# A change to a kernel

A Trainium2 kernel in raw Bass. Each change is traced through the code before it is run; then its result is given, and at the end why.

## The inputs

From the reference program:

~~~python
D_MODEL = 1024
BATCH = 1
SEQ = 512
DEPTH = 1
EPS = 1e-6
NEG = -1e30
A_HEADS = 8
A_KV_HEADS = 2
A_HEAD_DIM = 64
WINDOW = 128
BLOCK = 128
N_BUCKETS = 32
MAX_DISTANCE = 128
B_HEADS = 8
Q_LORA = 384
KV_LORA = 256
NOPE_DIM = 64
ROPE_DIM = 32
V_DIM = 64
ROPE_THETA = 10000.0
A_WIDTH = A_HEADS * A_HEAD_DIM
B_WIDTH = B_HEADS * V_DIM
MIX_WIDTH = A_WIDTH + B_WIDTH
IN_SPLITS = (A_WIDTH, A_KV_HEADS * A_HEAD_DIM, A_KV_HEADS * A_HEAD_DIM, Q_LORA, KV_LORA, ROPE_DIM)
IN_WIDTH = sum(IN_SPLITS)
N_EXPERTS = 16
EXPERT_FF = 1024
CAPACITY_FACTOR = 2
GRID_W = 64
CTX_LEN = 256
N_MIXERS = 2
A_HEADS_2 = 4
A_DK = 128
A_DV = 256
N_DIR = 2
CHUNK = 64
D_FF = 2816
A_PROJ = 2 * A_HEADS_2 * A_DK + A_HEADS_2 * A_DV + D_MODEL + 2 * N_DIR * A_HEADS_2
N_A = sum(1 for i in range(DEPTH) if i % N_MIXERS == 0)
N_B = DEPTH - N_A
_drawn_inputs = setup_inputs
def setup_inputs(seed=0):
    out = dict(first_inputs(seed))
    for name, value in second_inputs(seed + 1).items():
        if name != "x":
            out[name + "_2"] = value
    return out
def setup_inputs(seed=0):
    import zlib
    import numpy as np
    out = dict(_drawn_inputs(seed))
    spreads = {}
    factors = {'a_sink': 8.0,
     'b_mod_2': 3.183,
     'g_mix_2': 3.853,
     'g_ffn_2': 5.35,
     'a_head_gain_2': 8.0,
     'f_b_conv_2': 8.0}
    for name, (base, spread) in spreads.items():
        noise = np.random.default_rng([zlib.crc32(name.encode()), seed]).standard_normal(out[name].shape)
        drawn = base * np.exp(spread * noise) if base else spread * noise
        out[name] = __import__('jax').numpy.asarray(drawn.astype(out[name].dtype))
    for name, factor in factors.items():
        out[name] = (out[name] * factor).astype(out[name].dtype)
    return out
~~~

## The kernel

This version passes the check below. Parts that the changes do not touch are left out, as marked.

~~~python
from contextlib import ExitStack
import math
import numpy as np
import concourse.bass as bass
from concourse import mybir
F32 = mybir.dt.float32
F32R = mybir.dt.float32r
ALU = mybir.AluOpType
ACT = mybir.ActivationFunctionType
AX = mybir.AxisListType
P = 128
S = 512
D = 1024
NT = S // P
KD = D // P
HALF = 512
# ... lines 17 to 22 left out
NEXP, CAP, PAIRS = 16, 64, 8
# ... lines 24 to 27 left out
CTXN = 256
NCT = CTXN // P
ALLN = CTXN + S
FF = 2816
# ... lines 32 to 38 stand in the diff
XR = 24576
PERS = 28672
T16 = 33280
Z = 37376
QKV = 43136
SPARE = 51328
WORDS = 53190
SHARED = {
# ... lines 47 to 51 left out
    "pe_moe": "x_pe_posb x_pe_g x_pe_xe x_pe_xT x_pe_aT x_pe_sc x_used",
    "act_moe": "x_sil x_aT x_xe_a x_xT_a x_ye_a x_yhi",
    "dve_moe": "x_selcur x_onehot x_GT x_xe_d x_xT_d x_gcol x_act x_ye_d x_ylo x_add",
# ... lines 55 to 57 left out
    "act_front": "csil xT_h wi_h z_a zsqA zsqC stA_s stC_s zc qT_a kz",
    "act_window": "Ae Aes ptA_a oTa modrow",
# ... lines 60 to 69 left out
    "dve_latent": "qb_d kv_d kr0 krr_t krr qkn qrr_t qk mc gcols sumG gate_row ql_b kl_b negB Brec Bp",
    "dve_router": "x1 rs2h h2 h2T_d h2lo lgx lgm lgs lgr aff topk sel slots pos posT",
# ... lines 72 to 89 left out
    def inc(self, name, key=0, by=1):
        shared = SEM_OF.get(name, name)
        self.count[shared] = self.count.get(shared, 0) + by
        self.here[name, key] = self.count[shared]
        return self.sem(name), by
    def at(self, name, key=0):
        return self.sem(name), self.value(name, key)
# ... lines 97 to 122 left out
def program(nc, I, out, known):
    gate_dram = nc.dram_tensor("gate_rows_dram", (2, D), F32, kind="Internal").ap()
    hc_dram = nc.dram_tensor("ctx_cols_dram", (P, KD * CTXN), F32, kind="Internal").ap()
# ... lines 126 to 128 left out
    with ctx:
        M = Marks(nc, ctx, known)
        inc, at = M.inc, M.at
        base = -(-nc.sbuf_base // 32) * 32
        SB = ctx.enter_context(nc.sbuf_tensor("sb", [P, WORDS], F32))
        def place(name, off, n, dtype):
            return nc.alloc_sbuf_tensor_at(name, [P, n], dtype, offset=base + 4 * off)
        R_LOW = place("r_low", 0, 12288, F32R)
        R_MID = place("r_mid", 12288, 12288, F32R)
        R_TOP = place("r_top", T16, 9728, F32R)
        R_ACT = place("r_act", QKV + 3072, 5120, F32R)
        R_H = place("r_h", QKV, 6144, F32R)
        RAW = place("raw", 0, 12288, F32)
        CONV = place("conv", SPARE, 3 * S, F32)
        PS = ctx.enter_context(nc.psum_tensor("ps", [P, 8 * HALF], F32))
        def sb(off, *shape):
            n = int(np.prod(shape))
            v = SB[:, off:off + n]
            if len(shape) == 2:
                return v.rearrange("p (a b) -> p a b", a=shape[0])
            if len(shape) == 3:
                return v.rearrange("p (a b c) -> p a b c", a=shape[0], b=shape[1])
            return v
        def view(v, *shape):
            return v.rearrange("p (a b) -> p a b", a=shape[0])
        def bank(b, n=HALF):
            return PS[:, b * HALF:b * HALF + n]
        where = [PERS]
        def small(*shape):
            v = sb(where[0], *shape)
# ... lines 159 to 165 stand in the diff
        TABS = where[0]
        tabq, tabk = small(4, 4, 16), small(4, 4, 16)
# ... lines 168 to 174 stand in the diff
        mxA, negA, sumA, esA = small(32), small(32), small(32), small(32)
        negB, sumB = small(32), small(32)
        mc = small(2, 48)
        gs1, gs2, gsc = small(8), small(8), small(8)
        wr = small(KD, 16)
# ... lines 180 to 182 left out
        wg = view(place("gate_weights", where[0], KD * 16, F32)[:, :], KD)
        where[0] += KD * 16
        sm4 = small(8)
        aff = small(NT, 16)
        posT = small(NT, 16)
        tmp64 = small(NT, 16)
        max8 = small(2, 8)
        gcol = small(2)
        relb = small(AH)
# ... lines 192 to 197 stand in the diff
        w_in, w_in_lo, w_in_hi = (view(v[:, 0:KD * 1440], KD) for v in (RAW, R_LOW, R_MID))
        w_qb = sb(W_QB, 3, 768)
        w_kvb = sb(W_KVB, 2, 1024)
# ... lines 201 to 203 left out
        xT_hi = [place(f"r_xhi{k}", T16 + k * S, S, F32R) for k in range(KD)]
        xT_lo = [place(f"r_xlo{k}", QKV + k * S, S, F32R) for k in range(KD)]
        junk = sb(QKV + 7168, D)
        zsq = sb(XR, NT, QKW)
        zqk = sb(Z, NT, QKW)
        zr = sb(Z + NT * QKW, NT, ZR)
        cqT = sb(Z, 5, S)
        qTa = sb(QKV, 4, S)
        kz = sb(QKV + 2048, 2, S)
        bias = sb(QKV + 4096, AH, 384)
# ... lines 214 to 216 left out
        qb = sb(QKV, NT, 768)
        kb = sb(QKV + 3072, NT, 768)
        vb = sb(QKV + 6144, NT, 512)
        pB = [sb(o, S) for o in (SPARE, SPARE + S, SPARE + 2 * S, Z + 4096)]
# ... lines 221 to 223 left out
        qkT_hi, qkT_lo = ([[place(f"r_{part}{j}{h}", o + 1024 * n + 512 * j, S, F32R)[0:BW, :] for j in range(2)]
                           for h, o in enumerate((Z, Z + 2048, RING + 6 * SLOT, RING + 7 * SLOT))] for n, part in enumerate(("bh", "bl")))
# ... lines 226 to 229 left out
        h2 = sb(Z, NT, D)
        h2T = sb(QKV + 4096, 2, KD, P)
        g2row = sb(QKV + 6144, D)
        junk2 = sb(SPARE + 512, D)
        rows16 = sb(Z + 4096, 2, S)
# ... lines 235 to 255 stand in the diff
        qTm = sb(21504, MH, S)
        xc = [sb(SLOT_AT[6], D), sb(SLOT_AT[6] + D, D)]
        hcT = sb(SLOT_AT[7], KD, CTXN)
        vc = sb(SLOT_AT[6], NCT, HALF)
        w_vc = sb(SLOT_AT[10], KD, HALF)
        xn = sb(12288, NT, D)
        cn = sb(QKV + 6144, ALLN)
        Mn = sb(QKV + 6912, 2, S)
        cn_hi = place("r_cnh", QKV + 6912, ALLN, F32R)[0:36, :]
        cn_lo = place("r_cnl", QKV + 6144, ALLN, F32R)[0:36, :]
        ident_r = place("r_id", QKV + 7680, 40, F32R)[0:36, :]
        gates = sb(Z, 5, ALLN)
        osig = sb(Z, NT, D)
        xs = sb(T16, NT, D)
        ym = sb(T16, NT, D)
        cb = [sb(Z + 4096, 2, ALLN), sb(SPARE, 2, ALLN)]
        dw = [sb(o, 2, ALLN) for o in (QKV + 4608, QKV + 1536, QKV + 3072)]
        ptM = sb(QKV, 2, ALLN)
# ... lines 274 to 280 stand in the diff
        conv = view(CONV[:, :], 3, S)
        def b_unit(u):
# ... lines 283 to 297 left out
        hT_lo, hT_x = ([place(f"r_h{n}{k}", T16 + k * S, S, dt)[:, :] for k in range(KD)] for n, dt in (("l", F32R), ("x", F32)))
        hcT_hi = [R_H[:, 4096 + k * CTXN:4096 + (k + 1) * CTXN] for k in range(KD)]
        CTX_AT = 12288 + 11264, T16 + 7936
        hcT_lo = [place(f"r_cl{k}", CTX_AT[k // 4] + k % 4 * CTXN, CTXN, F32R)[:, :] for k in range(KD)]
        hc_half = [place(f"r_cx{i}", CTX_AT[i], 4 * CTXN, F32) for i in range(2)]
        hcT_x = [hc_half[k // 4][:, k % 4 * CTXN:(k % 4 + 1) * CTXN] for k in range(KD)]
# ... lines 304 to 336 left out
        def _(pe):
# ... lines 338 to 356 left out
            pe.transpose(bank(0, 8), vrow[0:8, 0, :], ident[0:8, 0:8]).then_inc(*inc("pe_ln1"))
# ... lines 358 to 375 left out
            for half in range(2):
                if half:
                    pe.wait_ge(*at("vec_in", "last"))
                    pe.transpose(bank(nb("vec2", ("cols2", 0)), P), vrow[:, 1, :], ident).then_inc(*inc("pe_vec2"))
                for k in range(KD):
# ... lines 381 to 385 left out
                    if half == 0 and k == 2:
                        claim(7, ("cols", 0))
                        pe.wait_ge(*at("vec1_in", "last"))
                        pe.transpose(bank(7, P), vrow[:, 0, :], ident).then_inc(*inc("pe_vec"))
# ... lines 390 to 428 left out
            def mod_rows(k):
                for half in range(2):
                    m = 2 * k + half
                    pe.wait_ge(*at(f"w_mod{m % 3}", m))
                    for j2 in range(6):
                        r, j = divmod(6 * half + j2, 4)
                        mm = pe.matmul(PS[32 * j:32 * j + 32, (5 + r) * HALF:(6 + r) * HALF], csil[:, k, :],
                                       w_mod[:, m % 3, j2 * HALF:(j2 + 1) * HALF], start=(k == 0), stop=(k == KD - 1),
                                       skip_group_check=True)
                    mm.then_inc(*inc("pe_mod", m))
            turn[0] = 0
            a_scores(0)
            for r in range(3):
                claim(5 + r, ("modrow", r))
            pe.wait_ge(*at("csil"))
            for b in range(8):
                n, g = divmod(b, 2)
                lo, hi = keys(n)
# ... lines 447 to 454 stand in the diff
                    for kk in range(nk):
                        tr = pe.transpose(bank(x)[:, kk * P:(kk + 1) * P], pA[:, 4 * (b % 2) + i, kk * P:(kk + 1) * P], ident)
# ... lines 457 to 471 left out
            for t in range(NT):
# ... lines 473 to 478 left out
                for c in range(2):
                    x = nb(("kv", t, c), ("kv_" + "ad"[c], t), banks=5)
                    for k in range(2):
# ... lines 482 to 489 stand in the diff
                    pe.wait_ge(*at("modrow", r))
                    for q in range(4):
                        tr = pe.transpose(bank(x)[:, q * P:(q + 1) * P], modrow[:, r, q * P:(q + 1) * P], ident)
# ... lines 493 to 585 left out
            def turn_h2(t):
                for kh in range(2):
                    x = nb(("h2T", t, kh), ("h2T_" + "da"[kh], t), banks=7)
                    pe.wait_ge(*at("h2", (t, kh)))
# ... lines 590 to 639 left out
            def turn_xe(i):
                pe.wait_ge(*at("x_xe_d", i))
                pe.wait_ge(*at("x_xe_a", i))
                for j in range(2):
                    claim(6 + j, ("x_xT_" + "da"[j], i))
                    for q in range(4):
                        c, odd = divmod(4 * j + q, 2)
                        tr = pe.transpose(bank(6 + j)[:, q * P:(q + 1) * P], xe[:, 256 * c + odd:256 * (c + 1):2], ident)
                    tr.then_inc(*inc("x_pe_xT", (i, j)))
            def turn_act(i, e):
                claim(3, ("x_aT", (i, e)))
                pe.wait_ge(*at("x_act", (i, e)))
# ... lines 652 to 654 left out
                tr.then_inc(*inc("x_pe_aT", (i, e)))
# ... lines 656 to 665 left out
            def weights(i, n, b, lhsT, adds=None):
                for ch in range(4):
                    c = 24 * i + 4 * n + ch
                    pe.wait_ge(*at(f"w_slot{c % RINGN}", c))
                    for kk in range(2):
                        k = 2 * ch + kk
                        for hf in range(2):
                            mm = pe.matmul(PS[64 * hf:64 * hf + 64, b * HALF:(b + 1) * HALF], lhsT(k),
                                           ring[c % RINGN][:, kk, hf * HALF:(hf + 1) * HALF],
                                           start=(k == 0), stop=(k == KD - 1), skip_group_check=True)
                    mm.then_inc(*inc("x_used", c))
# ... lines 677 to 685 stand in the diff
                pe.wait_ge(*at("x_xT_d", i))
                pe.wait_ge(*at("x_xT_a", i))
                weights(i, 0, claim(0, ("x_sil", (i, 0))), tokens(0))
                weights(i, 1, claim(1, ("x_act", (i, 0))), tokens(0), adds=0)
# ... lines 690 to 694 left out
                weights(i, 3, claim(0, ("x_act", (i, 1))), tokens(1))
                if i + 1 < PAIRS:
                    gather(i + 1)
                pe.wait_ge(*at("x_aT", (i, 0)))
# ... lines 699 to 702 left out
                pe.wait_ge(*at("x_aT", (i, 1)))
# ... lines 704 to 708 left out
            con = hcT_hi, hcT_lo, CTXN
# ... lines 710 to 730 left out
            def m_bcast(h, d):
                claim(6, ("cb", (h, d)))
                claim(7, ("cb", (h, d)))
                row = ident_r[:, 32 * d + h:32 * d + h + 1].broadcast_to([36, P])
# ... lines 735 to 772 left out
            def m_scores(u):
# ... lines 774 to 778 left out
                pe.matmul(bank(b + 1), qTm[:, h, n * P:(n + 1) * P], kTm[:, h, CTXN:ALLN], start=True, stop=True).then_inc(*inc("pe_Ms", u))
# ... lines 780 to 910 left out
        def _(eng):
            act_ = nc.scalar.activation
            def copy(o, i_, scale=1.0, bias=0.0):
                return act_(o, i_, ACT.Identity, bias=bias, scale=scale)
            v1 = vrow[:, 0, :]
            eng.wait_ge(*at("vrow0"))
            def rows(dst, r, name, n):
                eng.dma_start(dst[r:r + n, :], I[name].rearrange("a (r c) -> (a r) c", c=P)).then_inc(*inc("vec1_in", "last", 16))
            eng.dma_start(v1[C_LN1:C_LN1 + 8, :], I["ln1_g"].rearrange("a (r c) -> (a r) c", c=P)).then_inc(*inc("ln1_in", 0, 16))
# ... lines 920 to 927 left out
            eng.dma_start(v1[C_CC:C_CC + 8, :], I["c_ctx_2"].rearrange("(r c) -> r c", c=P)).then_inc(*inc("vec1_in", "last", 16))
# ... lines 929 to 938 left out
            def w_round(k):
                if k in (0, 1, 2, 4, 6):
                    eng.wait_ge(*at(f"w_in{W_PART.index(k)}"))
# ... lines 942 to 958 left out
            a.then_inc(*inc("csil"))
# ... lines 960 to 1069 left out
            for r in range(3):
                eng.wait_ge(*at("pe_mod", 15))
                copy(modrow[:, r, :], bank(5 + r)).then_inc(*inc("modrow", r))
# ... lines 1073 to 1090 left out
            def h2_evac(t):
# ... lines 1092 to 1095 left out
                copy(h2hi[t][:, :], h2[:, t, :]).then_inc(*inc("h2hi", t))
            for t in range(NT):
                if t == NT - 1:
                    for k in range(KD):
                        eng.wait_ge(*at("pe_hcT", k // 2))
                        o = k % 2 * CTXN
                        act_(hcT[:, k, :], bank(bank_of["hcT", k // 2])[:, o:o + CTXN], ACT.Identity, scale=gsc[:, k:k + 1],
# ... lines 1103 to 1114 left out
                if t == 0:
                    eng.wait_ge(*at("xc_in"))
                    for tt in range(NCT):
                        if tt:
                            eng.wait_ge(*at("ssqc", tt - 1))
                        act_(sb(SLOT_AT[7], D), xc[tt], ACT.Square, accum_out=ssq[:, 12 + tt:13 + tt]).then_inc(*inc("ssqc", tt))
# ... lines 1121 to 1131 left out
                copy(vc[:, tt, :], bank(bank_of["vc", tt])).then_inc(*inc("vc", tt))
            def x_rows(i):
                eng.wait_ge(*at("x_pe_xe", (i, 1)))
# ... lines 1135 to 1141 stand in the diff
                copy(ye[64 * e:64 * e + 64, 0:HALF], PS[0:64, b * HALF:(b + 1) * HALF]).then_inc(*inc("x_ye_a", (i, e)))
            x_rows(0)
            x_cols(0)
            for i in range(PAIRS):
# ... lines 1146 to 1159 stand in the diff
                y_rows(i, 1)
                eng.wait_ge(*at("x_ye_a", (i, 1)))
                eng.wait_ge(*at("x_ye_d", (i, 1)))
# ... lines 1163 to 1186 left out
            eng.wait_ge(*at("hc_in"))
# ... lines 1188 to 1210 left out
            for n, (kind, j) in enumerate(PROJ):
                if n + 2 < len(PROJ):
                    round_proj(n + 2)
                if kind == "k":
                    for h in (2 * j, 2 * j + 1):
                        eng.wait_ge(*at("pe_kl", h))
                        copy(kTm[:, h, CTXN:ALLN], bank(bank_of["kl", h]), scale=MDK ** -0.5).then_inc(*inc("kl", h))
                    for h in (2 * j, 2 * j + 1):
                        eng.wait_ge(*at("pe_kc", h))
                        copy(kTm[:, h, 0:CTXN], bank(bank_of["kc", h], CTXN), scale=MDK ** -0.5).then_inc(*inc("kc", h))
# ... lines 1221 to 1303 left out
            for t in range(NT):
                eng.wait_ge(*at("x2", (1, t)))
                act_(sb(Z + 4096, D), x_res[:, t, :], ACT.Square, accum_out=ssq[:, t:t + 1]).then_inc(*inc("ssq4", t))
# ... lines 1307 to 1335 left out
        def _(eng):
# ... lines 1337 to 1339 left out
            ve.memset(csil, 0.0).then_inc(*inc("csil0"))
# ... lines 1341 to 1358 left out
            for k in range(1, KD):
                w_rest(k)
                if k == 3:
# ... lines 1362 to 1364 left out
                    ve.tensor_tensor(bvec[0:AH, :], bank(6)[0:AH, :], outside[0:AH, :], ALU.add).then_inc(*inc("bvec"))
# ... lines 1366 to 1370 left out
            for t in range(NT):
# ... lines 1372 to 1387 left out
                ve.tensor_reduce(st[:, t, 0:10], zsq[:, t, :].rearrange("p (h d) -> p h d", d=AD), AX.X, ALU.add).then_inc(*inc("stA", t))
                eng.wait_ge(*at("stA", t))
                ve.tensor_scalar(st[:, t, 0:10], st[:, t, 0:10], EPS, None, ALU.add).then_inc(*inc("stA_e", t))
# ... lines 1391 to 1398 left out
                ve.tensor_scalar(st[:, t, 10:13], st[:, t, 10:13], EPS, None, ALU.add).then_inc(*inc("stC_e", t))
# ... lines 1400 to 1410 left out
            def a_soft1(b):
# ... lines 1412 to 1426 left out
                ve.tensor_tensor(esA[:, x], sink[:, 4 * g:4 * g + 4], negA[:, x], ALU.add).then_inc(*inc("esA0", b))
            def sum_a(n):
                eng.wait_ge(*at("sqA", 2 * n + 1))
                ve.tensor_reduce(sumO[:, 0, n * P:(n + 1) * P], sqA[:, n % 2, :, :].rearrange("p k q -> p q k"), AX.X,
                                 ALU.add).then_inc(*inc("sumA", n))
            eng.wait_ge(*at("bias_in"))
            a_soft1(0)
            for b in range(8):
# ... lines 1435 to 1439 left out
                ve.tensor_tensor(esA[:, x], esA[:, x], sumA[:, x], ALU.add).then_inc(*inc("Aden", b))
# ... lines 1441 to 1456 left out
            for t in range(NT):
# ... lines 1458 to 1469 left out
                ve.tensor_reduce(st2[:, 1, t, :], s_[:, 768:1280].rearrange("p (h w) -> p h w", w=NOPE), AX.X, ALU.add).then_inc(*inc("st2r", t))
# ... lines 1471 to 1504 left out
            def sum_b(g):
# ... lines 1506 to 1509 left out
                ve.tensor_tensor(o, o, sqG[:, g % 2, :], ALU.add).then_inc(*inc("sumG", g))
# ... lines 1511 to 1544 left out
            def h2_rest(t):
                eng.wait_ge(*at("pe_h2T", (t, 1)))
                eng.wait_ge(*at("h2hi", t))
# ... lines 1548 to 1553 stand in the diff
                        if part:
                            eng.wait_ge(*at("x1", (t, 0, hf)))
                        eng.wait_ge(*at("pe_wo", (t, part, hf)))
                        ve.scalar_tensor_tensor(o, bank(bank_of["wo", t, part, hf]), rO[:, 4 * part + t:4 * part + t + 1], o,
                                                ALU.mult, ALU.add).then_inc(*inc("x1", (t, part, hf)))
# ... lines 1559 to 1572 left out
                ve.scalar_tensor_tensor(rs[:, c], ssq[:, 5 + 2 * t:6 + 2 * t], 1.0 / D, rs[:, c], ALU.mult, ALU.add).then_inc(*inc("rs2e", t))
# ... lines 1574 to 1576 left out
                for hf in range(2):
                    s_ = slice(hf * HALF, (hf + 1) * HALF)
                    ve.scalar_tensor_tensor(h2[:, t, s_], x_res[:, t, s_], rs[:, c], g2row[:, s_], ALU.mult, ALU.mult).then_inc(*inc("h2", (t, hf)))
# ... lines 1580 to 1586 left out
            ve.tensor_reduce(sm4[:, 4:8], tmp64, AX.X, ALU.add).then_inc(*inc("lgs"))
# ... lines 1588 to 1599 left out
            eng.wait_ge(*at("topk", 2 * (CAP // 8) - 1))
            ve.tensor_scalar(sel, work, 0.0, None, ALU.is_lt).then_inc(*inc("sel"))
            eng.wait_ge(*at("sel"))
            ve.tensor_tensor_scan(scan16, ones[0:16, 0:1].broadcast_to([16, S]), sel, 0.0, ALU.mult, ALU.add).then_inc(*inc("slots"))
# ... lines 1604 to 1608 left out
            def choose(i):
# ... lines 1610 to 1612 left out
                ve.tensor_copy(selcur.rearrange("p (e c) -> p e c", e=2),
                               ident[0:16, 2 * i:2 * i + 2].unsqueeze(2).broadcast_to([16, 2, CAP])).then_inc(*inc("x_selcur", i))
                for e in range(2):
                    a = ve.tensor_tensor(onehot[:, :, e * CAP:(e + 1) * CAP],
                                         posT[:, :, 2 * i + e:2 * i + e + 1].broadcast_to([P, NT, CAP]),
                                         slot_row.unsqueeze(1).broadcast_to([P, NT, CAP]), ALU.is_equal)
                a.then_inc(*inc("x_onehot", i))
            def x_rows(i):
                eng.wait_ge(*at("x_pe_xe", (i, 0)))
                ve.tensor_copy(xe[:, 0:HALF], bank(6)).then_inc(*inc("x_xe_d", i))
                eng.wait_ge(*at("x_pe_g", i))
                for e in range(2):
                    a = ve.tensor_copy(gcol[64 * e:64 * e + 64, i % 2:i % 2 + 1],
                                       PS[64 * e:64 * e + 64, 5 * HALF + 2 * i + e:5 * HALF + 2 * i + e + 1])
# ... lines 1627 to 1638 stand in the diff
                b = 1 + e
                ve.tensor_copy(ye[64 * e:64 * e + 64, HALF:D], PS[64:P, b * HALF:(b + 1) * HALF]).then_inc(*inc("x_ye_d", (i, e)))
            def add_rows(i, n):
# ... lines 1642 to 1644 left out
                ve.tensor_tensor(o, o, bank(scatter_bank(i, n)), ALU.add).then_inc(*inc("x_add", (i, n)))
            choose(0)
            x_rows(0)
            x_cols(0)
            for i in range(PAIRS):
# ... lines 1650 to 1661 left out
                if i + 1 < PAIRS:
                    x_rows(i + 1)
# ... lines 1664 to 1699 left out
            for k in range(KD):
                eng.wait_ge(*at("pe_hT", k))
                ve.tensor_scalar(hT_x[k], bank(bank_of["hT", k]), gs1[:, k:k + 1], mc[:, 0, k:k + 1], ALU.mult, ALU.add).then_inc(*inc("hT", k))
# ... lines 1703 to 1720 left out
            add_gate_bias("gc", 0, CTXN)
# ... lines 1722 to 1728 left out
            ve.tensor_tensor_scan(BC, one_row, LF, 0.0, ALU.mult, ALU.add).then_inc(*inc("bc"))
# ... lines 1730 to 1735 left out
            ve.tensor_tensor(BC, BC, TM, ALU.add).then_inc(*inc("bm"))
            eng.wait_ge(*at("bm"))
            ve.tensor_copy(Mn[0:4, 0, :], TM[0:4, CTXN:ALLN])
            ve.tensor_copy(Mn[0:4, 1, :], BC[0:4, CTXN:ALLN])
            ve.tensor_copy(Mn[32:36, 0, :], gates[32:36, 2, CTXN:ALLN][:, ::-1])
            ve.tensor_copy(Mn[32:36, 1, :], gates[32:36, 3, CTXN:ALLN][:, ::-1]).then_inc(*inc("Mn", "last"))
            ve.tensor_copy(cn[32:36, 0:CTXN], gates[32:36, 4, 0:CTXN][:, ::-1])
            ve.tensor_copy(cn[32:36, CTXN:ALLN], gates[32:36, 4, CTXN:ALLN][:, ::-1]).then_inc(*inc("cn", "last"))
            for n, (kind, j) in enumerate(PROJ):
# ... lines 1745 to 1748 left out
                        eng.wait_ge(*at("pe_ql", h))
                        ve.tensor_copy(qTm[:, h, :], bank(bank_of["ql", h])).then_inc(*inc("ql", h))
                if kind == "v":
# ... lines 1752 to 1763 stand in the diff
                    for d in range(2):
                        a = ve.tensor_scalar(negM[:, :, d, :], cols[:, :, 0, 32 * d:32 * d + 4], -1.0, None, ALU.mult)
# ... lines 1766 to 1768 left out
            def m_weights(u):
# ... lines 1770 to 1775 left out
                L, lo = CTXN + (n + 1) * P, CTXN + n * P
                eng.wait_ge(*at("pe_Ms", u))
                eng.wait_ge(*at("Df", u))
                ve.tensor_tensor_reduce(f[:, 0:L], f[:, 0:L], s_[:, 0:L], 1.0, 0.0, ALU.mult, ALU.add, dM[:, 0:1])
                eng.wait_ge(*at("Db", u))
                ve.tensor_tensor_reduce(w_[:, 0:CTXN], w_[:, 0:CTXN], s_[:, 0:CTXN], 1.0, 0.0, ALU.mult, ALU.add, dM[:, 1:2])
                ve.tensor_tensor_reduce(w_[:, lo:ALLN], w_[:, lo:ALLN], s_[:, lo:ALLN], 1.0, 0.0, ALU.mult, ALU.add, dM[:, 2:3]).then_inc(*inc("Mw", u))
                eng.wait_ge(*at("Mw", u))
                ve.tensor_tensor(dM[:, 1:2], dM[:, 1:2], dM[:, 2:3], ALU.add).then_inc(*inc("Mw1", u))
# ... lines 1785 to 1793 left out
            for u in range(16):
# ... lines 1795 to 1801 left out
                ve.scalar_tensor_tensor(m_[:, lo:lo + P], w_[:, lo:lo + P], r, m_[:, lo:lo + P], ALU.mult, ALU.add).then_inc(*inc("Mp_d", u))
                if u < 14:
                    m_weights(u + 2)
                if u == 14:
                    eng.wait_ge(*at("ym", 11))
                    ve.tensor_scalar(rsv[:, :, 0:3], ssq.rearrange("p (n h) -> p n h", h=MH)[:, :, 0:3], EPS, None, ALU.add).then_inc(*inc("rsAe"))
# ... lines 1808 to 1827 left out
            ve.tensor_scalar(rsv[:, :, 3:4], ssq.rearrange("p (n h) -> p n h", h=MH)[:, :, 3:4], EPS, None, ALU.add).then_inc(*inc("rsMe"))
# ... lines 1829 to 1872 left out
            for k in range(KD):
                eng.wait_ge(*at("pe_hF", k))
                ve.tensor_scalar(hF_x[k], bank(bank_of["hF", k]), gs2[:, k:k + 1], mc[:, 0, 24 + k:25 + k],
                                 ALU.mult, ALU.add).then_inc(*inc("hF_d", k))
# ... lines 1877 to 1881 left out
            for q, (kind, j) in enumerate(PIECES):
                if q + 1 < len(PIECES):
                    rest_of_piece(q + 1)
                for f in (2 * j, 2 * j + 1) if kind == "up" else ():
                    g, c = bank(bank_of["gate", f]), conv[:, f % 3, :]
                    eng.wait_ge(*at("cv1", f))
                    ve.scalar_tensor_tensor(c[:, GRID:S], g[:, 0:S - GRID], col2[:, C_CONV + f:C_CONV + f + 1], c[:, GRID:S],
                                            ALU.mult, ALU.add).then_inc(*inc("cv0", f))
                    eng.wait_ge(*at("cv0", f))
                    ve.scalar_tensor_tensor(c[:, 0:S - GRID], g[:, GRID:S], col2[:, C_CONV + 2 * NF + f:C_CONV + 2 * NF + f + 1],
                                            c[:, 0:S - GRID], ALU.mult, ALU.add).then_inc(*inc("cv", f))
# ... lines 1893 to 1908 left out
        def _(eng):
            eng.memset(vrow.rearrange("p a b -> p (a b)"), 1.0).then_inc(*inc("vrow0"))
            eng.wait_ge(*at("vrow0"))
            v2 = vrow[:, 1, :]
            def rows(dst, r, name, n):
                eng.dma_start(dst[r:r + n, :], I[name].rearrange("a (r c) -> (a r) c", c=P)).then_inc(*inc("vec_in", "last", 16))
            eng.dma_start(v2[C_CONV:C_CONV + 66, :], I["f_w_conv_2"].rearrange("a k (r c) -> (a k r) c", c=P)).then_inc(*inc("vec_in", "last", 16))
            rows(v2, C_BCONV, "f_b_conv_2", NF)
            rows(v2, C_HG, "a_head_gain_2", 8)
            for r, name in ((C_AQ, "a_q_norm_g"), (C_AK, "a_k_norm_g")):
                for e in range(2):
                    eng.dma_start(v2[r:r + 1, 64 * e:64 * e + 64], I[name]).then_inc(*inc("vec_in", "last", 16))
            eng.dma_start(v2[C_BQN:C_BQN + 1, 0:64], I["b_qn_g"]).then_inc(*inc("vec_in", "last", 16))
            eng.dma_start(v2[C_BKN:C_BKN + 1, 0:64], I["b_kn_g"]).then_inc(*inc("vec_in", "last", 16))
            for q in range(4):
                eng.dma_start(v2[C_BG:C_BG + 1, 32 * q:32 * q + 4], I["a_b_gate_2"][:, 4 * q:4 * q + 4]).then_inc(*inc("vec_in", "last", 16))
            eng.dma_start(gq.rearrange("p a b -> p (a b)"), I["b_qr_g"].broadcast_to([P, ROPE])).then_inc(*inc("rope_in", 0, 16))
            eng.dma_start(gk.rearrange("p a b -> p (a b)"), I["b_kr_g"].broadcast_to([P, ROPE])).then_inc(*inc("rope_in", 0, 16))
            eng.dma_start(sink, I["a_sink"].broadcast_to([P, AH])).then_inc(*inc("rope_in", 0, 16))
            eng.wait_ge(*at("hcT", KD - 1))
            eng.dma_start(hc_dram, hcT.rearrange("p k q -> p (k q)")).then_inc(*inc("hc_out", 0, 16))
            eng.wait_ge(*at("vc", NCT - 1))
            eng.dma_start(vc_dram, vc.rearrange("p t f -> p (t f)")).then_inc(*inc("vc_out", 0, 16))
            eng.wait_ge(*at("x_used", NCHUNK - 1))
# ... lines 1933 to 1961 left out
        def _(sp):
            sp.dma_start(SB[:, PERS:PERS + P + CAP + 1 + 128], I["const_a"]).then_inc(*inc("const_in", 0, 16))
            xv = I["x"].rearrange("a (t p) d -> p (a t) d", p=P)
            for t in range(NT):
                sp.dma_start(x_res[:, t, :], xv[:, t, :]).then_inc(*inc(f"x_in{t}", 0, 16))
            wv = I["w_in"].rearrange("a (k p) n -> p (a k) n", p=P)
            for j in range(5):
                k = slice(W_PART[j], W_PART[j + 1])
                sp.dma_start(w_in[:, k, :], wv[:, k, :]).then_inc(*inc(f"w_in{j}", 0, 16))
                if j == 1:
                    sp.dma_start(modrow[0:32, 0:2, :].rearrange("p a b -> p (a b)"), I["const_b"][0:32, :]).then_inc(*inc("hot_in", 0, 16))
                    sp.dma_start(relb[0:32, :], I["rel_bias"]).then_inc(*inc("relb_in", 0, 16))
            sp.wait_ge(*at("bvec_out"))
            sp.dma_start(bias, bass.AP(bvec_dram.tensor, P - 1, [[S - 1, P], [P * S, AH], [1, 384]])).then_inc(*inc("bias_in", 0, 16))
            wm = I["w_mod_2"].rearrange("a (k p) n -> p (a k) n", p=P)
            sp.wait_ge(*at("pe_z", (3, 2)))
            for m in range(16):
                if m == 3:
                    sp.dma_start(w_qb, I["w_qb"].rearrange("a (k p) n -> p (a k) n", p=P)).then_inc(*inc("w_qb", 0, 16))
                    sp.dma_start(w_kvb, I["w_kvb"].rearrange("a (k p) n -> p (a k) n", p=P)).then_inc(*inc("w_kvb", 0, 16))
                    sp.dma_start(wr, I["w_router"].rearrange("a (k p) n -> p (a k) n", p=P)).then_inc(*inc("wr_in", 0, 16))
# ... lines 1983 to 1985 left out
            sp.dma_start(w_o, I["w_o"].rearrange("a (k p) n -> p (a k) n", p=P)).then_inc(*inc("w_o", 0, 16))
            experts = [I[n].rearrange("a e (c p j) f -> (a e) c p (j f)", p=P, j=2) for n in ("w_gate", "w_up", "w_down")]
            def expert_load(c):
                kind, e = EXPERT_ORDER[c % 24 // 4]
                s = c % RINGN
                if c >= RINGN:
# ... lines 1992 to 2020 stand in the diff
            for i in range(2):
                sp.dma_start(hc_half[i][:, :], hc_dram[:, 4 * CTXN * i:4 * CTXN * (i + 1)]).then_inc(*inc("hc_in", 0, 16))
            ow = I["a_w_out_2"].rearrange("a (k p) n -> p (a k) n", p=P)
            uw = I["f_w_up_2"].rearrange("a (k p) n -> p (a k) n", p=P)
            freed = {8: proj_end(11), 9: ("pe_w2", (0, 3)), 10: ("pe_w2", (1, 3))}
            for q in range(3, len(PIECES)):
                freed[8 + q] = piece_end(q - 3)
# ... lines 2028 to 2039 left out
            dwn = I["f_w_down_2"].rearrange("a (f p) n -> p (a f) n", p=P)
            for n, (kind, j) in enumerate(PROJ):
                sp.wait_ge(*(at(*proj_end(n - 3)) if n >= 3 else at("x_used", NCHUNK - 10 + n)))
                if n == 3:
                    for t in range(NCT):
# ... lines 2045 to 2057 stand in the diff
            piece(8)
            sp.wait_ge(*at("pe_Mt", 15))
            sp.wait_ge(*at("pe_Mo", 15))
            sp.wait_ge(*at("Mp_d", 15))
            sp.wait_ge(*at("gate_out"))
            sp.wait_ge(*at("ptM_d", 15))
            for g in range(2):
                sp.dma_start(ga_b[:, g, :], gate_dram[g:g + 1, :].broadcast_to([P, D])).then_inc(*inc("ga_in", 0, 16))
            sp.dma_start(gfin, I["g_final_2"].rearrange("(a n) -> a n", a=1).broadcast_to([P, D])).then_inc(*inc("gfin_in", 0, 16))
# ... lines 2067 to 2074 left out
_INS = ["x", "rel_bias", "ln1_g", "w_in", "a_q_norm_g", "a_k_norm_g", "a_sink", "cq_norm_g", "w_qb", "ckv_norm_g",
        "w_kvb", "b_qn_g", "b_qr_g", "b_kn_g", "b_kr_g", "out_a_g", "out_b_g", "w_o", "ln2_g", "w_router", "w_gate",
        "w_up", "w_down", "c_2", "ctx_2", "c_ctx_2", "w_mod_2", "b_mod_2", "g_mix_2", "g_ffn_2", "a_w_in_2",
# ... lines 2078 to 2091 left out
~~~

## The check

Each version is built for the chip and then run in the instruction-level simulator with its race detector on. The run must end, and the outputs must be finite and agree with the reference within bounds. A version can fail by a data race, a semaphore race, a deadlock, NaN or inf, wrong values, a read of memory that it has not written, or a refusal by the build. The simulator fills memory that was never written with NaN and refuses most reads of bytes that still belong to an earlier tile.

## Change 1, to the kernel above

~~~diff
--- before.py
+++ after.py
@@ -32,7 +32,7 @@
 NF = FF // P
 GRID = 64
 SLOT = 2048
-RINGN = 14
+RINGN = 16
 NCHUNK = 24 * PAIRS
 RING = 0
 W_IN, W_QB, W_KVB, W_O = 0, 11520, 13824, 16384
@@ -159,7 +159,6 @@
             where[0] += int(np.prod(shape))
             return v
         ident, slot_row, slot_col, cosT, sinT = small(P), small(CAP), small(1), small(4, 16), small(4, 16)
-        vrow = small(2, P)
         col1, col2 = small(P), small(P)
         gq, gk = small(2, 16), small(2, 16)
         where[0] += -where[0] % 8
@@ -168,7 +167,6 @@
         sink, nsink = small(AH), small(AH)
         qcolA, qcolB = small(1), small(1)
         ones = small(P)
-        csil = small(KD, 32)
         ssq, rs = small(16), small(16)
         st = small(NT, 13)
         st2 = small(3, NT, 8)
@@ -192,6 +190,8 @@
         where[0] += -where[0] % 8
         MODROW = where[0]
         modrow = small(3, HALF)
+        vrow = small(2, P)
+        csil = small(KD, 32)
         R_MOD = place("r_mod", MODROW, 3 * HALF, F32R)
         assert where[0] <= T16, where[0] - T16
         hot, outside, bvec = modrow[:, 0, :], modrow[:, 1, :], modrow[:, 2, :]
@@ -235,21 +235,21 @@
         scan16, work = rows16[0:16, 0, :], rows16[0:16, 1, :]
         sel = sb(SPARE, S)[0:16, :]
         SLOT_AT = [RING + SLOT * n for n in range(12)] + [T16, T16 + SLOT]
-        ring = [sb(o, 2, D) for o in SLOT_AT]
+        RING_AT = SLOT_AT[10:14] + [MODROW, QKV + 6144] + SLOT_AT[0:10]
+        ring = [sb(o, 2, D) for o in RING_AT]
         posr = place("r_posr", TABS, S, F32R)[0:16, :]
         selcur = place("r_selcur", SELCUR, P, F32R)[0:16, :]
         h2hi = [place(f"r_h2hi{t}", QKV + t * D, D, F32R) for t in range(NT)]
         h2lo = [place(f"r_h2lo{t}", Z + t * D, D, F32R) for t in range(NT)]
-        xeT = sb(Z + 4096, KD, P)
-        act = sb(Z + 5120, S)
+        xeT = sb(Z + 4096, 2, KD, CAP)
         YEHI, YE = QKV + 4096, QKV + 5120
         yehi = place("r_yehi", YEHI, D, F32R)
         yelo = place("r_yelo", YE, D, F32R)
         ye = sb(YE, D)
-        xe = sb(QKV + 6144, D)
-        actT = sb(QKV + 7168, 2, 4, P)
+        xe = place("x_rows", YEHI, D, F32)
+        actT = [sb(Z + 4096, 4, P), sb(Z + 5120, 4, P)]
         GT = place("r_gt", SPARE, S, F32R)
-        sil = sb(SPARE + 512, S)
+        sil = act = sb(SPARE + 512, S)
         onehot = view(place("r_onehot", SPARE + 1024, NT * P, F32R)[:, :], NT)
         vm = sb(12288, 6, D)
         kTm = sb(18432, MH, ALLN)
@@ -274,7 +274,7 @@
         negM, floor = (v.rearrange("p (n d h) -> p n d h", n=NT, d=2) for v in (negA, sumA))
         rM, dM = mxA, sm4
         rsv = rs.rearrange("p (n h) -> p n h", h=MH)
-        bmrow = CONV[:, 0:D].rearrange("p (a b) -> p a b", a=2)
+        bmrow = sb(QKV + 7168, 2, HALF)
         GATE_AT = [(m // 4, m % 4, n) for n, m in enumerate((4, 5, 10, 11))]
         ga_b = sb(QKV, 2, D)
         gfin = sb(QKV + 2048, D)
@@ -447,8 +447,8 @@
                 nk = hi - lo + 1
                 if b < 7:
                     a_scores(b + 1)
-                if b in (1, 2, 4, 5, 6, 7):
-                    mod_rows((1, 2, 4, 5, 6, 7).index(b))
+                if b in (1, 2, 4, 5, 7):
+                    mod_rows((1, 2, 4, 5, 7).index(b))
                 for i in range(4):
                     x = nb(("At", b, i), ("ptA_" + "da"[i % 2], (b, i)), banks=5)
                     pe.wait_ge(*at("Ap", (b, i)))
@@ -482,8 +482,8 @@
                         mm = pe.matmul(bank(x), cqT[:, 3 + k, t * P:(t + 1) * P], w_kvb[:, k, c * HALF:(c + 1) * HALF],
                                        start=(k == 0), stop=(k == 1))
                     mm.then_inc(*inc("pe_kv", (t, c)))
-                if t == 1:
-                    mod_rows(6)
+            for k in range(5, KD - 1):
+                mod_rows(k)
             def turn_mod():
                 for r in range(3):
                     x = nb(("mc", r), ("mc", r))
@@ -677,9 +677,9 @@
                     if adds is not None and i:
                         scatter(i - 1, adds + ch)
             def tokens(e):
-                return lambda k: xeT[:, k, e * CAP:(e + 1) * CAP]
+                return lambda k: xeT[:, e, k, :]
             def hidden(e):
-                return lambda k: actT[:, e, k % 4, CAP * (k // 4):CAP * (k // 4) + CAP]
+                return lambda k: actT[e][:, k % 4, CAP * (k // 4):CAP * (k // 4) + CAP]
             gather(0)
             turn_xe(0)
             for i in range(PAIRS):
@@ -1135,7 +1135,7 @@
                 copy(xe[:, HALF:D], bank(7)).then_inc(*inc("x_xe_a", i))
             def x_cols(i):
                 eng.wait_ge(*at("x_pe_xT", (i, 1)))
-                copy(xeT[:, 4:8, :], bank(7).rearrange("p (k q) -> p k q", k=4)).then_inc(*inc("x_xT_a", i))
+                copy(xeT[:, :, 4:8, :].rearrange("p e k c -> p k e c"), bank(7).rearrange("p (k e c) -> p k e c", k=4, e=2)).then_inc(*inc("x_xT_a", i))
             def y_rows(i, e):
                 eng.wait_ge(*at("x_used", 24 * i + 16 + 4 * e + 3))
                 b = 1 + e
@@ -1146,14 +1146,14 @@
                 for e in range(2):
                     eng.wait_ge(*at("x_used", 24 * i + 8 * e + 3))
                     if i or e:
-                        eng.wait_ge(*at("x_act", (i, 0) if e else (i - 1, 1)))
+                        eng.wait_ge(*at("x_pe_aT", (i, 0) if e else (i - 1, 1)))
                     act_(sil, bank(2 * e), ACT.Silu).then_inc(*inc("x_sil", (i, e)))
                 eng.wait_ge(*at("x_pe_aT", (i, 0)))
-                copy(actT[:, 0, :, :], bank(3).rearrange("p (k q) -> p k q", k=4)).then_inc(*inc("x_aT", (i, 0)))
+                copy(actT[0], bank(3).rearrange("p (k q) -> p k q", k=4)).then_inc(*inc("x_aT", (i, 0)))
                 if i + 1 < PAIRS:
                     x_rows(i + 1)
                 eng.wait_ge(*at("x_pe_aT", (i, 1)))
-                copy(actT[:, 1, :, :], bank(3).rearrange("p (k q) -> p k q", k=4)).then_inc(*inc("x_aT", (i, 1)))
+                copy(actT[1], bank(3).rearrange("p (k q) -> p k q", k=4)).then_inc(*inc("x_aT", (i, 1)))
                 y_rows(i, 0)
                 if i + 1 < PAIRS:
                     x_cols(i + 1)
@@ -1548,6 +1548,12 @@
                 ve.tensor_tensor(h2lo[t][:, :], h2[:, t, :], h2hi[t][:, :].bitcast(F32), ALU.subtract).then_inc(*inc("h2lo", t))
             for t in range(NT):
                 c = slice(4 + t, 5 + t)
+                if t == 2:
+                    eng.wait_ge(*at("bmod_in"))
+                    for r, j4, i in GATE_AT:
+                        row = modrow[32 * j4:32 * j4 + 1, r, :]
+                        a = ve.tensor_tensor(row, row, bmrow[32 * j4:32 * j4 + 1, r - 1, :], ALU.add)
+                    a.then_inc(*inc("gate_row"))
                 for part in range(2):
                     for hf in range(2):
                         o = x_res[:, t, hf * HALF:(hf + 1) * HALF]
@@ -1627,12 +1633,10 @@
                 a.then_inc(*inc("x_gcol", i))
             def x_cols(i):
                 eng.wait_ge(*at("x_pe_xT", (i, 0)))
-                ve.tensor_copy(xeT[:, 0:4, :], bank(6).rearrange("p (k q) -> p k q", k=4)).then_inc(*inc("x_xT_d", i))
+                ve.tensor_copy(xeT[:, :, 0:4, :].rearrange("p e k c -> p k e c"), bank(6).rearrange("p (k e c) -> p k e c", k=4, e=2)).then_inc(*inc("x_xT_d", i))
             def act_rows(i, e):
                 eng.wait_ge(*at("x_used", 24 * i + 8 * e + 7))
                 eng.wait_ge(*at("x_sil", (i, e)))
-                if i or e:
-                    eng.wait_ge(*at("x_pe_aT", (i, 0) if e else (i - 1, 1)))
                 ve.tensor_tensor(act, sil, bank((1, 0)[e]), ALU.mult).then_inc(*inc("x_act", (i, e)))
             def y_rows(i, e):
                 eng.wait_ge(*at("x_used", 24 * i + 16 + 4 * e + 3))
@@ -1752,12 +1756,6 @@
                     for tt in (0, 2, 4)[j < 2:]:
                         eng.wait_ge(*at("pe_v", (j, tt)))
                         ve.tensor_copy(vm[:, tt, j * 256:(j + 1) * 256], bank(bank_of["v", j, tt], 256)).then_inc(*inc("v_d", (j, tt)))
-                if (kind, j) == ("v", 0):
-                    eng.wait_ge(*at("bmod_in"))
-                    for r, j4, i in GATE_AT:
-                        row = modrow[32 * j4:32 * j4 + 1, r, :]
-                        a = ve.tensor_tensor(row, row, bmrow[32 * j4:32 * j4 + 1, r - 1, :], ALU.add)
-                    a.then_inc(*inc("gate_row"))
                 if (kind, j) == ("v", 3):
                     eng.wait_ge(*at("floor"))
                     cols = bank(bank_of["mcol"], 288).rearrange("p (n j r) -> p n j r", j=2, r=36)
@@ -1992,29 +1990,38 @@
                     sp.wait_ge(*at("x_used", c - RINGN))
                 sp.dma_start(ring[s].rearrange("p j f -> p (j f)"), experts["guy".index(kind)][c // 24 * 2 + e, c % 4]).then_inc(*inc(f"w_slot{s}", c, 16))
             sp.wait_ge(*at("pe_mod", 15))
-            for c in range(4):
+            for c in range(6, 10):
                 expert_load(c)
             sp.wait_ge(*at("pe_Bo", 7))
             sp.dma_start(x_res, xv).then_inc(*inc("x_again", 0, 16))
             sp.dma_start(g2row, I["ln2_g"].broadcast_to([P, D])).then_inc(*inc("g2_in", 0, 16))
+            for r, j4, i in GATE_AT:
+                sp.dma_start(bmrow[32 * j4:32 * j4 + 1, r - 1, :], I["b_mod_2"][:, (4 * r + j4) * HALF:(4 * r + j4 + 1) * HALF]).then_inc(*inc("bmod_in", 0, 16))
             sp.wait_ge(*at("pe_on", 1))
             for t in range(NCT):
                 sp.dma_start(xc[t], I["ctx_2"][0, t * P:(t + 1) * P, :]).then_inc(*inc("xc_in", 0, 16))
-            for c in range(4, 6):
+            for c in (10, 11):
                 expert_load(c)
             aw = I["a_w_in_2"].rearrange("a (k p) n -> p (a k) n", p=P)
             sp.wait_ge(*at("pe_wo", (3, 1, 1)))
             sp.dma_start(w_vc, aw[:, :, 1024:1024 + HALF]).then_inc(*inc("w_vc", 0, 16))
             sp.dma_start(wg, I["a_w_in_2"].rearrange("a (k p) n -> p (a k) n", p=P)[:, :, 3072:3088]).then_inc(*inc("wg_in", 0, 16))
-            for c in (8, 9, 12, 13):
+            sp.wait_ge(*at("gate_row"))
+            for r, j4, i in GATE_AT:
+                sp.dma_start(gate_dram[i // 2:i // 2 + 1, (i % 2) * HALF:(i % 2 + 1) * HALF], modrow[32 * j4:32 * j4 + 1, r, :]).then_inc(*inc("gate_out", 0, 16))
+            for c in (14, 15, 2, 3):
                 expert_load(c)
+            sp.wait_ge(*at("gate_out"))
+            expert_load(4)
+            sp.wait_ge(*at("h2", (NT - 1, 1)))
+            expert_load(5)
             sp.wait_ge(*at("hc_out"))
             sp.wait_ge(*at("pe_vc", NCT - 1))
-            expert_load(7)
-            expert_load(10)
-            expert_load(11)
+            expert_load(0)
+            expert_load(1)
+            expert_load(13)
             sp.wait_ge(*at("vc_out"))
-            expert_load(6)
+            expert_load(12)
             for c in range(RINGN, NCHUNK):
                 expert_load(c)
             sp.wait_ge(*at("x_used", NCHUNK - 8))
@@ -2045,13 +2052,6 @@
                         sp.dma_start(vm[:, t, 0:HALF], vc_dram[:, t * HALF:(t + 1) * HALF]).then_inc(*inc("vc_in", 0, 16))
                 lo = {"k": 512, "q": 0, "v": 1024, "o": 2048}[kind] + 256 * j
                 sp.dma_start(view(p_raw(n), KD), aw[:, :, lo:lo + 256]).then_inc(*inc(f"proj{n % 3}", n, 16))
-                if n == 5:
-                    for r, j4, i in GATE_AT:
-                        sp.dma_start(bmrow[32 * j4:32 * j4 + 1, r - 1, :], I["b_mod_2"][:, (4 * r + j4) * HALF:(4 * r + j4 + 1) * HALF]).then_inc(*inc("bmod_in", 0, 16))
-                if n == 9:
-                    sp.wait_ge(*at("gate_row"))
-                    for r, j4, i in GATE_AT:
-                        sp.dma_start(gate_dram[i // 2:i // 2 + 1, (i % 2) * HALF:(i % 2 + 1) * HALF], modrow[32 * j4:32 * j4 + 1, r, :]).then_inc(*inc("gate_out", 0, 16))
             sp.wait_ge(*at(*proj_end(11)))
             for i in range(2):
                 sp.dma_start(view(wo2_raw[i], KD), ow[:, :, i * HALF:(i + 1) * HALF]).then_inc(*inc(f"w2_in{i}", 0, 16))
~~~

### Trace

1. Hunks in order.
 - `RINGN` 14 to 16: `w_slot14` and `w_slot15` appear, and every `c % RINGN` changes.
 - `vrow` (256 words) and `csil` (256) move to just behind `modrow`.
 - `RING_AT` rotates the slots and adds MODROW and QKV+6144.
 - `xeT` becomes [2, KD, CAP]; `act` shares `sil`; `xe` moves onto `yehi`; `actT[0]` goes to Z+4096 and `actT[1]` to Z+5120.
 - `bmrow` moves from CONV to QKV+7168.
 - PE: `mod_rows` 5 and 6 move behind the kv loop; `tokens` and `hidden` are reindexed.
 - ACT: `x_cols`, the wait before `sil`, the `actT` copies.
 - DVE: `gate_row` moves to t == 2 of the x1 loop; `x_cols` changes; two `x_pe_aT` waits go.
 - SP: preload order, `bmod_in`, `gate_out` and new waits; the PROJ copies of these go.

2. Small area. The old and new lists contain the same words; the 256 of `vrow` and the 256 of `csil` are each a multiple of 8, so the `% 8` roundings add what they did. MODROW falls by 512, and `modrow` 1536 + `vrow` 256 + `csil` 256 = 2048 words, exactly one slot. Ring slot 4 ends at the unchanged `where[0]`, which the assert holds at or below T16. The `const_a` load of 128+64+1+128 = 321 words still covers `ident` through `sinT`, as `vrow` came after them. No space problem.

3. Ring order. `SLOT_AT` has 14 entries, so `RING_AT` has 4+2+10 = 16. Index 0,1 = 20480, 22528; 2,3 = T16, T16+2048; 4 = MODROW; 5 = QKV+6144; 6..15 = 0, 2048, ..., 18432. The preloads are 6-9, 10, 11, 14, 15, 2, 3, 4, 5, 0, 1, 13, 12: each of 0..15 once. By address they follow the old waits:
 - 6-9 are 0..8191 after `pe_mod` 15;
 - 10, 11 are 8192..12287 after `pe_on`;
 - 14, 15 are the `w_o` space after `pe_wo`;
 - 0, 1 are `w_vc` after `pe_vc`;
 - 13 is `hcT` after `hc_out`;
 - 12 is `vc` after `vc_out`.

 Steady state: c = 16 waits `x_used` 0, the middle c = 100 waits 84, c = 191 waits 175. Each reload waits for its own slot.

4. Does the tail still free the addresses that PROJ loads reuse? The wait is `at("x_used", NCHUNK - 10 + n)`: 182, 183, 184. Old 182 % 14 = 0 gave address 0. New 182 % 16 = 6 gives `RING_AT[6]` = 0; 183 gives 2048; 184 gives 4096. The chunks still open after 184 are 185..191, indices 9..15, addresses 6144..18432: the same set as old slots 3..9. The rotation preserves the tail.

5. New slot 4. Readers of the old bytes: `csil` ends with `pe_mod` 15; `vrow` with the early transposes; `modrow` with `turn_mod` and the gate DMAs. SP waits `gate_row`, sends the four rows, waits `gate_out` (64 for four DMAs), then runs `expert_load(4)`. The Trainium skill's DMA page says that only the full increment means all data landed; four increments are all awaited here, so no partial count passes.

6. Is `gate_row` early enough to collide with `turn_mod`? `GATE_AT` gives m = 4, 5, 10, 11: (1,0), (1,1), (2,2), (2,3), so `bmrow[.., r - 1, ..]` uses rows 0 and 1. At t == 2 DVE has waited for `pe_wo` (1, 1, 1). `turn_mod` waits for `modrow` on PE; its call is left out, but `mc` is listed in `dve_latent`, ahead of this phase. PE matmuls complete in program order, so those reads precede the add. Both inputs share partition 32*j4, so the quadrants match. The one increment sits on the last of four DVE instructions, and DVE is strict FIFO. `gate_row` stays a DVE member of its shared semaphore.

7. Does the SP/DVE exchange close a cycle? SP issues `bmod_in` right after `pe_Bo` 7, before its waits on `pe_on` and `pe_wo`. DVE at t == 2 needs only that DMA. Then `pe_wo` (3,1,1), `gate_row`, `gate_out` and `h2` follow, with `x_again` and `g2_in` already issued. `w_vc` and `wg` are issued ahead of the new waits. No printed need runs backwards.

8. `bmrow` at QKV+7168..8191 lies in `vb`, whose PV reads end by `pe_Bo` 7, the same guard as `g2row` beside it. Slot 5 covers `g2row` and `bmrow`; its load follows `gate_row` and `h2` (3, 1). Last use of slot 5 is c = 181, before the pairs finish, so the later `cn` and `Mn` do not meet it in printed code. Whether `R_ACT` is in use there during w_o is in left-out lines.

9. `mod_rows`. Trips: b = 1, 2, 4, 5, 7 give k = 0..4; `range(5, KD - 1)` gives 5, 6; 7 remains later in a left-out line, as it had to follow 6 before. `start` at 0 and `stop` at 7 keep order. The q/kv loop needs `w_qb` and `w_kvb`, issued at m == 3, so it does not need m = 10. Banks 5-7 stay outside `banks=5`.

10. `xeT`. Columns of the transposed bank are e*64 + c; "p (k e c)" splits them so, and the output view [p, k, e, c] has strides 64, 512, 1: three free dims, equal shapes. `tokens(e)` reads [128, 64] at `[e, k]`. Right values.

11. `actT[0]` covers Z+4096..4607, exactly `xeT` e = 0. Overwritten too soon? It is copied after `x_pe_aT` (i, 0), which needs `x_act` (i, 0), which waits `x_used` 24i+7: both e = 0 weight passes have ended. For i = 0 that is chunk 7, for i = 3 chunk 79, for i = 7 chunk 175. The reverse: ACT's `x_cols(i + 1)` follows `y_rows(i, 0)`, which waits 24i+19, the end of down e = 0. DVE's order around `x_cols(i + 1)` is left out, though ACT's mirrors it. `actT[1]` uses the retired `act` bytes.

12. In-place `act`. `sil` (i, 1) waits `x_pe_aT` (i, 0), and `sil` (i, 0) waits (i-1, 1): transposes have read the bytes. DVE waits `x_sil`, so the removed waits are covered. Cycle? `turn_act(i, 0)` needs `x_act` (i, 0), hence `sil` (i, 0) only; ACT already waits `x_pe_aT` (i-1, 1) in the previous trip. None.

13. `xe` on `yehi`. Scatter of pair i-1 reads `yehi` in pair i: `weights(i, 1, ..., adds=0)` does 0..3; the place of 4..7 is left out, presumably n = 2. `weights(i, 3, ...)` takes no adds, then `gather(i + 1)` runs, and `x_rows` waits for `x_pe_xe`. If 4..7 are at n = 2, PE order protects the reads. Reverse: ACT writes `yehi` (i) after `y_rows(i, 1)`, behind `x_cols(i + 1)`, which waits for the transposes of `xe`. First pair: `h2T` at QKV+4096 was read by the PE router work before `gather(0)`. Both halves have F32 views, and `x_pe_xT` uses `ident` in F32.

14. Two more semaphores are added; the running total cannot be formed from the printed lines.

15. No fault is established. The riskiest new access is `xe` written over `yehi`, closed by `eng.wait_ge(*at("x_pe_xe", (i, 1)))` forward and ACT's `x_cols(i + 1)` before `y_rows(i, 1)` backward, given scatter ahead of the gather. Next are `actT[0]` over `xeT` and the semaphore total. The consistent tail slots and guarded preloads support a forecast of a pass, with a data race as the leading alternative.

Verdict before the run: it passes the check (chance of passing: 79 in 100).

### Result

The version failed with a data race.

~~~text
RaceCondition: Single-core race (core 0)
READ(sb) without proper synchronization with prior op WRITE(r_cx1_133) that updates hc_in to 32, but this READ only waited on hc_in >= 0. The prior op is SDMA packets on HWDGE queue of SP (qSPDynamicHW) engines 0,1,2,3,4,5,6,7,8,9,10,11,12,13,14,15 (#240 on engine 0).
Prior Instruction I-11832 :  SP DMACopy out=[dt.float32@r_cx1_133_set:[[1024, 128], [1, 1024]]] in=[dt.float32@ctx_cols_dram_set+1024:[[2048, 128], [1, 1024]]] queue=qSPDynamicHW mode=Copy oob_is_err=True cce_op=AluOpType.bypass single_packet=False ant_dge_precooked=True  update:S[hc_in]+=16
Current Instruction I-3506 :  PE Matmult wait:S[w_slot9]>=192 out=[dt.float32@ps_set+512:[[4096, 64], [1, 512]]] in=[dt.float32@sb_set+6144:[[53190, 128], [1, 512]], dt.float32@sb_set+41728:[[53190, 128], [1, 64]]] start_tensor_calc=False stop_tensor_calc=False tile_size=(128, 64) tile_position=(0, 0) 
~~~

## Trying a fix

SP's write of `r_cx1` is unordered against a PE read of `sb`+41728. `CTX_AT[1]` is T16+7936 = 41216, so `hc_half[1]` fills 41216..42239. The change put `actT[0]` at Z+4096, words 41472..41983, and 41728 is its k = 2 block. PE's own `w_slot9` >= 192 is the twelfth load of slot 9, chunk 185: pair 7, down e = 0. SP loads `hc_half` after `x_used` NCHUNK - 8 = 184, which was enough for `xeT`, last read at 183, but down e = 0 reads `actT[0]` through 187. The load must wait for 187, NCHUNK - 5. `actT[1]`, 42496..43007, and `hc_half[0]`, 23552..24575, need no later wait. Raising SP's existing wait keeps the new layout.

~~~diff
--- before.py
+++ after.py
@@ -2025,5 +2025,5 @@
             for c in range(RINGN, NCHUNK):
                 expert_load(c)
-            sp.wait_ge(*at("x_used", NCHUNK - 8))
+            sp.wait_ge(*at("x_used", NCHUNK - 5))
             for i in range(2):
                 sp.dma_start(hc_half[i][:, :], hc_dram[:, 4 * CTXN * i:4 * CTXN * (i + 1)]).then_inc(*inc("hc_in", 0, 16))
~~~

Chunk 187 carries the last read of `actT[0]`, so both context loads now follow it. All expert loads are already issued before this wait, so PE can reach 187 without SP and no cycle arises. No semaphore or space is added. ACT and DVE pass pair 7 in program order before their later writes. The main risk is a fault after the expert phase that this race hid, likely in left-out users of the moved bytes. Chance of passing: 86 in 100.

The patched version passed the check.

The pass bears out the cause: with the wait at chunk 187, both context loads follow the last read of `actT[0]`. This cures the fault and keeps the new layout; the patched version was not run on a chip. It orders slightly more than needed: `hc_half[0]` could still go after 184, and the first three PROJ loads, guarded by 182 to 184, now also queue behind 187.

## Why change 1 failed

The rule comes from the message and from the Trainium skill's overview: engines that touch the same memory without synchronisation are a real hazard. Before the change `actT` stood at `QKV + 7168`, outside the landing area of `hc_half[1]`, and the wait for chunk 184 came after the last read of `xeT` inside it. A chip can overwrite hidden activations before PE reads them; it was not run there.

The trace in hindsight. Step 11 asked whether `actT[0]` overwrites `xeT` too soon and closed on that pair alone. It took `xeT` and `actT` to be the only tenants of Z+4096. Step 4 examined the tail only for ring slots against PROJ loads and never visited `sp.wait_ge(*at("x_used", NCHUNK - 8))`, which stands as a context line at the end of the SP hunk. The printed lines were enough to find the overlap.

Step 15's forecast therefore rested on too little: the preloads were guarded, but the `hc_half` load comes after them and was never checked. Step 15 also ranked `xe` over `yehi` as the riskiest new access, ahead of the bytes at Z+4096 that failed. Step 13 rested partly on "presumably n = 2", which was a guess. The slot arithmetic of steps 3 and 4 holds, and the patched version showed no second fault.

To carry over. When a buffer moves, list every other name that covers its new addresses, late DMA destinations included, and check each wait that guards them, fixed counts included, against the new tenant's last read.
